# A change to a kernel

A Trainium2 kernel in Tile. Each change is traced through the code before it is run; then its result is given, and at the end why.

## The inputs

From the reference program:

~~~python
D_MODEL = 1024
BATCH = 1
SEQ = 1024
DEPTH = 1
CHUNK = 64
Q_BLOCK = 128
SB_HEADS = 16
SB_HEAD_DIM = D_MODEL // SB_HEADS
SB_WIDTH = SB_HEADS * SB_HEAD_DIM
CONV_WIDTH = D_MODEL
CONV_K = 3
N_BRANCH = 2
FFN_HIDDEN = -(-8 * D_MODEL // (3 * 256)) * 256
IN_WIDTH = 3 * SB_WIDTH + 3 * CONV_WIDTH + N_BRANCH * D_MODEL
EPS = 1e-6
kernel_name = "stickbreak_shortconv_griffin_adaln_block"
_drawn_inputs = setup_inputs
def setup_inputs(seed: int = 0) -> dict:
    key = jax.random.key(seed)
    ks = jax.random.split(key, 18)
    f32 = jnp.float32
    def nrm(k, shape, fan_in):
        return jax.random.normal(k, shape, f32) * (fan_in ** -0.5)
    def gain(k, shape):
        return 1.0 + 0.02 * jax.random.normal(k, shape, f32)
    return {
        "x": jax.random.normal(ks[0], (BATCH, SEQ, D_MODEL), f32),
        "c": jax.random.normal(ks[1], (BATCH, D_MODEL), f32),
        "ada_w": nrm(ks[2], (DEPTH, D_MODEL, 6 * D_MODEL), D_MODEL),
        "ada_b": 0.02 * jax.random.normal(ks[3], (DEPTH, 6 * D_MODEL), f32),
        "ln1_g": gain(ks[4], (DEPTH, D_MODEL)),
        "w_in": nrm(ks[5], (DEPTH, D_MODEL, IN_WIDTH), D_MODEL),
        "q_norm_g": gain(ks[6], (DEPTH, SB_HEAD_DIM)),
        "k_norm_g": gain(ks[7], (DEPTH, SB_HEAD_DIM)),
        "conv_w": nrm(ks[8], (DEPTH, CONV_K, CONV_WIDTH), CONV_K),
        "w_branch_a": nrm(ks[9], (DEPTH, SB_WIDTH, D_MODEL), SB_WIDTH),
        "w_branch_b": nrm(ks[10], (DEPTH, CONV_WIDTH, D_MODEL), CONV_WIDTH),
        "w_out": nrm(ks[11], (DEPTH, D_MODEL, D_MODEL), D_MODEL),
        "ln2_g": gain(ks[12], (DEPTH, D_MODEL)),
        "w_ffn_gate": nrm(ks[13], (DEPTH, D_MODEL, FFN_HIDDEN), D_MODEL),
        "w_ffn_up": nrm(ks[14], (DEPTH, D_MODEL, FFN_HIDDEN), D_MODEL),
        "w_ffn_down": nrm(ks[15], (DEPTH, FFN_HIDDEN, D_MODEL), FFN_HIDDEN),
    }
def setup_inputs(seed=0):
    import zlib
    import numpy as np
    out = dict(_drawn_inputs(seed))
    spreads = {}
    factors = {'ln1_g': 2.738, 'q_norm_g': 8.0, 'k_norm_g': 8.0, 'ln2_g': 5.273}
    for name, (base, spread) in spreads.items():
        noise = np.random.default_rng([zlib.crc32(name.encode()), seed]).standard_normal(out[name].shape)
        drawn = base * np.exp(spread * noise) if base else spread * noise
        out[name] = __import__('jax').numpy.asarray(drawn.astype(out[name].dtype))
    for name, factor in factors.items():
        out[name] = (out[name] * factor).astype(out[name].dtype)
    return out
~~~

## The kernel

This version passes the check below. Parts that the changes do not touch are left out, as marked.

~~~python
from contextlib import ExitStack
import numpy as np
import concourse.bass as bass
import concourse.tile as tile
from concourse import mybir
from concourse.masks import make_identity
F32 = mybir.dt.float32
F32R = mybir.dt.float32r
AF = mybir.ActivationFunctionType
ALU = mybir.AluOpType
AX = mybir.AxisListType
PSUM = bass.MemoryType.PSUM
DRAM = bass.MemoryType.DRAM
P = 128
T = 1024
D = 1024
KT = D // P
H = 16
# ... lines 19 to 23 left out
def block_kernel(tc, x, x_t, cols, ada_1, ada_2, ada_row, w_q, w_kv, w_v1, w_cg, w_a, w_b, w_o, w_g, w_u, w_d, out):
    nc = tc.nc
    st = ExitStack()
    const = st.enter_context(tc.tile_pool(name="const", bufs=1, reuse_waits="tile"))
    bigp = st.enter_context(tc.tile_pool(name="bigp", bufs=1, reuse_waits="tile"))
    drp = st.enter_context(tc.tile_pool(name="drp", bufs=1, space=DRAM))
    uid = [0]
    def nm(s):
        uid[0] += 1
        return f"{s}_{uid[0]}"
    def big():
        return bigp.tile([P, KT, 512], F32R, tag="big", bufs=4, name=nm("big"))
    wps = [None, 0]
    def open_w(name, n):
        es = ExitStack()
        wps[:] = [es.enter_context(tc.tile_pool(name=name, bufs=1, reuse_waits="tile")), n]
        return es
    def load_w(src):
        wp, bufs = wps
        raw = gw.tile([P, 1024], F32, tag="raw", bufs=GR, name=nm("raw"))
        nc.sync.dma_start(raw, src)
        hi = wp.tile([P, 1024], F32R, tag="whi", bufs=bufs, name=nm("whi"))
        lo = wp.tile([P, 1024], F32R, tag="wlo", bufs=bufs, name=nm("wlo"))
        nc.scalar.activation(hi, raw, AF.Copy)
        nc.vector.tensor_tensor(out=lo, in0=raw, in1=hi.bitcast(F32), op=ALU.subtract)
        return hi, lo
    d_q = [drp.tile([KT, P, T], F32, name=f"d_q{e}") for e in range(2)]
    d_k = [drp.tile([KT, P, T], F32, name=f"d_k{e}") for e in range(2)]
    d_v = [drp.tile([T + 1, n], F32, name=f"d_v{n}_{e}") for e, n in enumerate((512, 256, 256))]
    d_yb = [[drp.tile([P, KT, 512], F32, name=f"d_yb{e}{n}") for n in range(2)] for e in range(2)]
    d_ya = [drp.tile([P, KT, 512], F32, name=f"d_ya{n}") for n in range(2)]
    d_sga = drp.tile([KT, P, T], F32, name="d_sga")
# ... lines 56 to 63 stand in the diff
    make_identity(nc, ident)
    mk = const.tile([P, D], F32, name="mk")
    nc.gpsimd.memset(mk, 0.0)
    nc.gpsimd.affine_select(out=mk[:, D - P:], in_=mk[:, D - P:], compare_op=ALU.is_ge, fill=1.0, base=-1,
                            pattern=[[-1, P]], channel_multiplier=1)
    one = const.tile([P, 1], F32, name="one")
    nc.vector.memset(one, 1.0)
    nc.scalar.activation(one, one, AF.Sigmoid)
    sel0 = const.tile([P, 30], F32, name="sel0")
    nc.vector.memset(sel0, 0.0)
    nc.vector.memset(sel0[:DH, 14:15], 1.0)
    nc.vector.memset(sel0[DH:, 15:16], 1.0)
    sel = const.tile([P, 30], F32R, name="sel")
    nc.scalar.activation(sel, sel0, AF.Copy)
    nhalf = const.tile([P, 8], F32, name="nhalf")
    nc.vector.memset(nhalf, -0.5)
    cst = const.tile([P, 98], F32, name="cst")
    nc.scalar.dma_start(cst, cols)
    ct, ln1, ln2 = cst[:, 0:8], cst[:, 8:16], cst[:, 16:24]
    acol = cst[:, 24:56].rearrange("p (m k) -> p m k", m=4)
    cw = cst[:, 56:80].rearrange("p (k t) -> p k t", k=8)
    qgc, kgc = cst[:, 80:81], cst[:, 81:82]
# ... lines 86 to 91 stand in the diff
    def rstd_of(ss, scale, pool, w, r=None, eng=nc.gpsimd):
        m = pool.tile([P, 8], F32, tag="rs_m", bufs=3, name=nm("rs_m"))
        if r is None:
            r = pool.tile([P, 8], F32, tag="rs_r", bufs=3, name=nm("rs_r"))[:, :w]
        eng.tensor_scalar(out=m[:, :w], in0=ss, scalar1=scale, scalar2=EPS, op0=ALU.mult, op1=ALU.add)
        nc.gpsimd.tensor_tensor(out=r, in0=m[:, :w], in1=nhalf[:, :w], op=ALU.pow)
        return r
    def half_prod(ps, w, fh, fl):
        wh = w[0].rearrange("p (k m) -> p k m", k=4)
        wl = w[1].rearrange("p (k m) -> p k m", k=4)
        for k in range(4):
            nc.tensor.matmul(ps, wh[:, k, :], fh[:, k, :], start=(k == 0), stop=False)
            nc.tensor.matmul(ps, wh[:, k, :], fl[:, k, :], start=False, stop=False)
            nc.tensor.matmul(ps, wl[:, k, :], fh[:, k, :], start=False, stop=(k == 3))
    def tt(eng, out, a, b, op):
        eng.tensor_tensor(out=out, in0=a, in1=b, op=op)
    psA = ExitStack()
    pps = psA.enter_context(tc.tile_pool(name="psA", bufs=1, space=PSUM, reuse_waits="tile"))
    def ps_pj():
        return pps.tile([P, 512], F32, tag="pj", bufs=6, name=nm("pj"))
    def ps_tr():
        return pps.tile([P, 512], F32, tag="tr", bufs=2, name=nm("tr"))
    md = ps_pj()
    GR, NG, GS, GS2 = 2, 2, 4, 3
    gws = ExitStack()
    gw = gws.enter_context(tc.tile_pool(name="wpl", bufs=1, reuse_waits="tile"))
# ... lines 118 to 128 left out
    xp = sx.enter_context(tc.tile_pool(name="phx", bufs=1, side="right", reuse_waits="tile"))
    sa_ = ExitStack()
    adp = sa_.enter_context(tc.tile_pool(name="adp", bufs=1, side="right", reuse_waits="tile"))
    i0 = len(nc.cur_bb.bb.instructions)
    s1 = ExitStack()
    sp = s1.enter_context(tc.tile_pool(name="start", bufs=1, reuse_waits="tile"))
    xts = xp.tile([P, KT, T], F32, name="xts")
    def xt(k, n=None):
        ns = slice(0, T) if n is None else slice(n * 512, n * 512 + 512)
        return xts[:, k, ns]
    xqs = [bigp.tile([P, 4, D], F32, tag="big", bufs=4, name=nm("xq")) for n in range(2)]
# ... lines 140 to 155 left out
    def load_wq(qt):
        wp, bufs = wps
        raw = gw.tile([P, 1024], F32, tag="raw", bufs=GR, name=nm("raw"))
        nc.sync.dma_start(raw, w_kv[qt // 4, qt % 4])
        hi = wp.tile([P, 1024], F32R, tag="whi", bufs=bufs, name=nm("whi"))
        lo = wp.tile([P, 1024], F32R, tag="wlo", bufs=bufs, name=nm("wlo"))
# ... lines 162 to 164 left out
    def split_hi(k):
        cs = slice(k % 2 * 512, k % 2 * 512 + 512)
        nc.scalar.activation(wq[k // 2][0][:, cs], wraw[k // 2][:, cs], AF.Copy)
    def split_lo(k):
        cs = slice(k % 2 * 512, k % 2 * 512 + 512)
        hi, lo = wq[k // 2]
        nc.vector.tensor_tensor(out=lo[:, cs], in0=wraw[k // 2][:, cs], in1=hi[:, cs].bitcast(F32), op=ALU.subtract)
    def split_w(q):
        hi, lo = wq[q]
# ... lines 174 to 212 left out
    def norm_x(k, *n):
        src = xt(k, *n)
        nc.vector.scalar_tensor_tensor(out=src, in0=src, scalar=a1[:, k:k + 1],
                                       in1=rsp[n[0]] if n else rs, op0=ALU.mult, op1=ALU.mult)
    def make_hi(k, n):
        src = xt(k, n)
        nc.scalar.activation(hh[n][:, k, :], src, AF.Identity, bias=mod[:, 0, k:k + 1])
    def make_lo(k, n):
        src = xt(k, n)
        nc.vector.scalar_tensor_tensor(out=hl[n][:, k, :], in0=src, scalar=mod[:, 0, k:k + 1],
                                       in1=hh[n][:, k, :].bitcast(F32), op0=ALU.add, op1=ALU.subtract)
    def mm_tok(ps, i, w, k0, k1, parts=(0, 1, 2)):
        n, t0 = i // 4, (i % 4) * P
        for k in range(k0, k1):
            wh = w[k // 2][0][:, (k % 2) * 512:(k % 2) * 512 + 512]
            wl = w[k // 2][1][:, (k % 2) * 512:(k % 2) * 512 + 512]
            sh = hh[n][:, k, t0:t0 + P]
            sl = hl[n][:, k, t0:t0 + P]
# ... lines 231 to 278 left out
    s2 = ExitStack()
    ap = s2.enter_context(tc.tile_pool(name="pha", bufs=1, reuse_waits="tile"))
    s2b = ExitStack()
    mp = s2b.enter_context(tc.tile_pool(name="phm", bufs=1, side="right", reuse_waits="tile"))
# ... lines 283 to 309 left out
    def finish_k(ps, i, ch):
        sq = gw.tile([P, 512], F32, tag="wlo", bufs=GS, name=nm("qsq"))
        nc.scalar.activation(sq, ps, AF.Square)
        ss = ap.tile([P, 8], F32, tag="qss", bufs=3, name=nm("qss"))
# ... lines 314 to 320 left out
        tr = ps_tr()
# ... lines 322 to 324 left out
        hi, lo = hl_[:, 0], hl_[:, 1]
        nc.scalar.activation(hi, tr, AF.Identity, scale=kgc)
# ... lines 327 to 337 left out
    tails = []
# ... lines 339 to 369 left out
    ftp = ftx.enter_context(tc.tile_pool(name="phft", bufs=1, side="right", reuse_waits="tile"))
# ... lines 371 to 375 left out
    def g_raw(src):
        raw = gw.tile([P, 1024], F32, tag="raw", bufs=GR, name=nm("raw"))
        last_raw[0] = nc.sync.dma_start(raw, src)
        return raw
    last_raw = [None]
    split_at = [gw]
    def g_split(src):
        split_at.append(split_at.pop(0))
        hi, lo = (split_at[0].tile([P, 512], F32R, tag=t_, bufs=GS if split_at[0] is gw else GS2, name=nm(t_))
# ... lines 385 to 390 left out
        ps = g_bank()
# ... lines 392 to 397 left out
    pre = {}
    def first_two(g):
        sec, j = gates[g]
        raw = g_raw(w_of(sec, j))
        return g_prod(g_split(raw[:, :512]), 0), g_prod(g_split(raw[:, 512:]), 1)
    for g in range(NG):
        pre[g] = first_two(g)
# ... lines 405 to 407 left out
    def two_raw(g):
        sec, j = gates[g]
        return g_raw(w_of(sec, j)), g_raw(w_of(sec, j + 4))
    s2.close()
    sw.close()
    sg_ = ExitStack()
    gp = sg_.enter_context(tc.tile_pool(name="phg1", bufs=1, reuse_waits="tile"))
    split_at.append(gp)
# ... lines 416 to 419 left out
    def g_big():
        return gp.tile([P, T + 2], F32, tag="uu", bufs=2, name=nm("uu"))
    def mods_later():
        csb, cab = g_big()[:, :D], gp.tile([P, D], F32, tag="tr", bufs=2, name=nm("cab"))
        nad = 0
        nc.scalar.dma_start(cab, ada_row[0:1, :].broadcast_to([P, D]))
        nc.scalar.activation(csb, cab, AF.Sigmoid)
        tt(nc.vector, cab, cab, csb, ALU.mult)
        yield
        for q, sec in enumerate(SECS):
            ms = gp.tile([P, 8], F32, tag="msum", bufs=2, name=nm("msum"))
            for k in range(KT):
                tag = ("uu", "sq", "uu", "sq", "tr")[nad % 5]
                ad = g_big()[:, :D] if tag == "uu" else gp.tile([P, D], F32, tag=tag, bufs=2, name=nm("ad"))
                nad += 1
                nc.scalar.dma_start(ad, ada_2[q, k])
                nc.vector.tensor_tensor_reduce(out=ad, in0=ad, in1=cab, scale=1.0, scalar=0.0, op0=ALU.mult,
                                               op1=ALU.add, accum_out=ms[:, k:k + 1])
# ... lines 438 to 456 stand in the diff
    ml = mods_later()
    uu = []
    nss = [0, 0]
    ccs = {}
    def g_tile():
        return gp.tile([P, 512], F32, tag="t", bufs=2, name=nm("gt"))
    def put_q(c, m, n):
        sq2, hl_ = (gp.tile([P, 2, 512], F32R, tag=t_, bufs=2, name=nm("gt")) for t_ in ("sq", "tr"))
        hi, lo, sh, sl = hl_[:, 0], hl_[:, 1], sq2[:, 0], sq2[:, 1]
        nc.scalar.activation(hi, c, AF.Identity, scale=qgc)
        nc.vector.scalar_tensor_tensor(out=lo, in0=c, scalar=qgc, in1=hi.bitcast(F32), op0=ALU.mult, op1=ALU.subtract)
        nc.scalar.activation(c, c, AF.Square)
        nc.scalar.activation(sh, c, AF.Copy)
        tt(nc.vector, sl, c, sh.bitcast(F32), ALU.subtract)
        for e, t in ((0, hi), (1, lo)):
            nc.scalar.dma_start(d_q[e][m, :, n * 512:(n + 1) * 512], t.bitcast(F32))
        pmm.append((m, n, sh, sl))
    def sum_q(m, n, *sq):
        for t in sq:
            nc.tensor.matmul(ssq[n], sel[:, 14 - 2 * m:30 - 2 * m], t, start=(nss[n] == 0), stop=(nss[n] == 15))
            nss[n] += 1
    def end_q():
        ss = [g_tile()[:H] for n in range(2)]
        for n in range(2):
            nc.scalar.activation(ss[n], ssq[n], AF.Copy)
        yield
        tr = g_bank()
        for i in range(8):
            nc.tensor.transpose(tr[:, i * H:(i + 1) * H], ss[i // 4][:, i % 4 * P:(i % 4 + 1) * P], ident[:H, :H])
        ms = gp.tile([P, 8, H], F32, name="ms16")
# ... lines 487 to 516 left out
    for g, (sec, j) in enumerate(gates):
        raw, raw2 = raws
        p1, p2 = pre[g] if g in pre else (g_prod(g_split(raw[:, :512]), 0), g_prod(g_split(raw[:, 512:]), 1))
        a11, a12, a21, a22 = raw[:, :512], raw[:, 512:], raw2[:, :512], raw2[:, 512:]
        s1, s2_, s3, s4 = (gp.tile([P, 512], F32, tag=f"ws{q}", bufs=1, name=nm("ws")) for q in range(4))
# ... lines 522 to 527 left out
        c11, c21, c12, c22 = (gp.tile([P, 512], F32, tag=f"c{q}", bufs=2, name=nm("c")) for q in range(4))
# ... lines 529 to 552 left out
        p6 = g_prod(g_split(s2_), 5)
# ... lines 554 to 584 left out
    pps = psB.enter_context(tc.tile_pool(name="psB", bufs=1, space=PSUM, reuse_waits="tile"))
    fpool = ExitStack()
    fp = fpool.enter_context(tc.tile_pool(name="phf", bufs=1, reuse_waits="tile"))
    fqpool = ExitStack()
    ptp = fqpool.enter_context(tc.tile_pool(name="php", bufs=1, side="right", reuse_waits="tile"))
    fq = fqpool.enter_context(tc.tile_pool(name="phg", bufs=1, side="right", reuse_waits="tile"))
    s3 = ExitStack()
    bp = s3.enter_context(tc.tile_pool(name="phb", bufs=1, reuse_waits="tile"))
    NPT = 5
    pts = [ptp.tile([P, D], F32, name=f"pt{j}") for j in range(NPT)]
    def att_load(h):
        pr, e0 = h // 2, (h % 2) * DH
        sqt = bp.tile([P, T], F32R, tag="sq", bufs=2, name=nm("sqt"))
# ... lines 598 to 604 left out
        if h % 2 == 0:
            d, c0 = (d_v[0], pr * P) if h < 8 else (d_v[1 + (h - 8) // 4], pr % 2 * P)
# ... lines 607 to 611 left out
    def att_dv(h):
# ... lines 613 to 616 left out
        vt = vts[h] = bp.tile([P, KT, P], F32R, tag="vt", bufs=2, name=nm("vt"))
# ... lines 618 to 624 left out
    def turn_vlast(e, vl):
        tr = pps.tile([P, 512], F32, tag="tr", bufs=NTR, name=nm("tr"))
# ... lines 627 to 656 left out
    def att_trans(h, i):
        pt, off = ptof.pop((h, i)), D - (i + 1) * P
        for b0 in range(0, i + 1, 4):
            nb = min(4, i + 1 - b0)
            key = (h, i // 2, b0 // 4)
            if key not in ats:
                ats[key] = (bp.tile([P, 4, 256], F32R, tag="ath", bufs=3, name=nm("ath")),
                            bp.tile([P, 4, 256], F32R, tag="atl", bufs=3, name=nm("atl")))
            th, tl = ats[key]
            tr = pps.tile([P, 512], F32, tag="tr", bufs=NTR, name=nm("tr"))
            for j in range(nb):
                nc.tensor.transpose(tr[:, j * P:(j + 1) * P], pt[:, off + (b0 + j) * P:off + (b0 + j + 1) * P], ident)
            c0 = (i % 2) * P
            src = tr[:, :nb * P].rearrange("p (j t) -> p j t", t=P)
# ... lines 671 to 674 left out
    def att_av(h, g):
        pr, e0 = h // 2, (h % 2) * DH
        vt = vts[h]
        o = pps.tile([P, 256], F32, tag="o", bufs=1, name=nm("o"))
        for j in range(2 * g + 2):
            c0 = P if j == 2 * g + 1 else 0
# ... lines 681 to 685 left out
        for e in range(2):
            nc.scalar.activation(tmp[:, e * P:(e + 1) * P], o[:DH, e * P:(e + 1) * P], AF.Identity,
                                 bias=vlast[:, h, 2 * g + e:2 * g + e + 1])
        nc.vector.tensor_tensor(out=yv, in0=o[DH:], in1=tmp, op=ALU.add)
        hf, c0 = g // 2, (g % 2) * 256
        nc.sync.dma_start(d_ya[hf][e0:e0 + DH, pr, c0:c0 + 256], yv)
        yield (2 * g + 2) * 0.22
    NZ, NTR, NPJ, DAV, KQ = 2, 3, 2, 3, 2
# ... lines 694 to 719 left out
    def load_ch(src):
        raw = g_raw(src)
        return g_split(raw[:, :512]), g_split(raw[:, 512:])
    def mm_ch(ps, w, ah, al, k0=0, k1=KT):
        for k in range(k0, k1):
            wh, wl = (v[:, (k % 4) * P:(k % 4 + 1) * P] for v in w[k // 4])
            rh_, rl_ = (a[k] if isinstance(a, list) else a[:, k, :] for a in (ah, al))
            nc.tensor.matmul(ps, wh, rh_, start=(k == 0), stop=False)
            nc.tensor.matmul(ps, wh, rl_, start=False, stop=False)
            nc.tensor.matmul(ps, wl, rh_, start=False, stop=(k == KT - 1))
    def fillers():
        for e in range(2):
            w = []
            for j in range(2):
                with tc.issue_after(lastld[0].ins) if e else ExitStack():
                    raw = g_raw(w_v1[e, j])
                w += [g_split(raw[:, :512]), g_split(raw[:, 512:])]
            for i in range(8):
                n, t0 = i // 4, (i % 4) * P
                ps = ps_f()[:, :256]
                for k in range(KT):
                    if k == 4:
                        yield 1.3
                    wh, wl = (v[:, (k % 2) * 256:(k % 2) * 256 + 256] for v in w[k // 2])
                    sh, sl = hh[n][:, k, t0:t0 + P], hl[n][:, k, t0:t0 + P]
# ... lines 745 to 813 left out
    while True:
        with tc.high_priority():
            ca_ = next(at_, None)
        if ca_ is None:
            break
        ta += ca_
        with tc.issue_after(lastz[0].ins):
            fill(min(ta * ratio, FILL - TAIL))
    fill(FILL - TAIL)
    with tc.issue_after(lastav[0].ins):
# ... lines 824 to 843 stand in the diff
    for n in range(2):
        for k in range(KT):
            yr = fp.tile([P, 512], F32, tag="yr", bufs=2, name=nm("yr"))
            nc.sync.dma_start(yr, d_ya[n][:, k, :])
            tag, bufs = slots[n * KT + k]
            ya2 = bp.tile([P, 2, 512], F32R, tag=tag, bufs=bufs, name=nm("ya"))
            h_, l_ = ya2[:, 0], ya2[:, 1]
            nc.scalar.activation(h_, yr, AF.Copy)
            tt(nc.vector, l_, yr, h_.bitcast(F32), ALU.subtract)
            yah[n][k], yal[n][k] = h_, l_
# ... lines 854 to 860 stand in the diff
            nc.sync.dma_start(sa, d_sga[m, :, n * 512:(n + 1) * 512])
            mb = fp.tile([P, 512], F32, tag="st", bufs=3, name=nm("mb"))
            nc.sync.dma_start(mb, d_mb[m, :, n * 512:(n + 1) * 512])
            ps = ps_f()
            mm_ch(ps, w, yah[n], yal[n])
            nc.vector.tensor_tensor(out=sa, in0=ps, in1=sa, op=ALU.mult)
            nc.vector.tensor_tensor(out=sa, in0=sa, in1=mb, op=ALU.add)
            if m == 0:
                mh[n] = big()
                mlo[n] = big()
            nc.scalar.activation(mh[n][:, m, :], sa, AF.Copy)
            nc.vector.tensor_tensor(out=mlo[n][:, m, :], in0=sa, in1=mh[n][:, m, :].bitcast(F32), op=ALU.subtract)
    s3.close()
    fpool.close()
    gws.close()
    psB.close()
    psD = ExitStack()
    pps = psD.enter_context(tc.tile_pool(name="psD", bufs=1, space=PSUM, reuse_waits="tile"))
    sw = ExitStack()
# ... lines 880 to 885 stand in the diff
        raw = wp.tile([P, 1024], F32, tag="raw", bufs=3, name=nm("raw"))
        nc.sync.dma_start(raw, src)
        return raw
    def split(src):
        hi = wp.tile([P, 512], F32R, tag="whi", bufs=9, name=nm("whi"))
        lo = wp.tile([P, 512], F32R, tag="wlo", bufs=9, name=nm("wlo"))
# ... lines 892 to 1006 stand in the diff
    th, tl = big(), big()
    rh[4], rh[5], rl[4], rl[5] = th[:, 4:8], th[:, 0:4], tl[:, 4:8], tl[:, 0:4]
# ... lines 1009 to 1034 stand in the diff
        p7 = bank()
        prod(p7, split(s3), 6)
        tt(nc.vector, c22, p7, c12, ALU.add)
        tt(nc.vector, c21, p7, c21, ALU.add)
        p3 = bank()
        prod(p3, split(s4), 2)
        tt(nc.vector, c12, p3, c12, ALU.add)
        p4 = bank()
        prod(p4, split(a22), 3)
        tt(nc.vector, c21, p4, c21, ALU.add)
        return c11, c12, c21, c22
    d_f = {(q, j): drp.tile([P, 1024], F32, name=f"d_f{q}_{j}") for q in range(7) for j in range(NJ)}
    def put_f(q, j, src):
        fs = cp.tile([P, 2, 512], F32R, tag="fs", bufs=3, name=nm("fs"))
        nc.scalar.activation(fs[:, 0], src, AF.Copy)
        tt(nc.vector, fs[:, 1], src, fs[:, 0].bitcast(F32), ALU.subtract)
        (nc.gpsimd if j == NJ - 1 else nc.scalar).dma_start(d_f[q, j], fs.rearrange("p a t -> p (a t)").bitcast(F32))
    for j in range(NJ):
        gate = strassen(j, 0, w_g)
        for o in gate:
            nc.scalar.activation(o, o, AF.Silu)
        up = strassen(j, 1, w_u)
        f11, f12, f21, f22 = gate
        for o, u in zip(gate, up):
            tt(nc.vector, o, u, o, ALU.mult)
        feng = nc.vector if j == NJ - 1 else nc.gpsimd
        put_f(0, j, f11)
        put_f(1, j, f21)
        fa, fb = ct("fa", 1), ct("fb", 1)
        tt(feng, fa, f12, f22, ALU.add)
        tt(feng, fb, fa, f11, ALU.subtract)
        put_f(5, j, fb)
        put_f(4, j, fa)
        tt(feng, fb, f21, fb, ALU.subtract)
        tt(feng, fa, f11, f12, ALU.subtract)
        put_f(6, j, fa)
# ... lines 1071 to 1076 stand in the diff
    wd = [bigp.tile([P, 4, 1024], F32, tag="big", bufs=4, name=nm("wd")) for n in range(4)]
    wd = [w_[:, n, :] for w_ in wd for n in range(4)] + [e2.tile([P, 1024], F32, name=nm("wdx")) for n in range(2 * NJ - 16)]
    def get_f(q, j):
        f = e2.tile([P, 2, 512], F32R, tag="f", bufs=6, name=nm("f"))
        last_f[0] = nc.sync.dma_start(f.rearrange("p a t -> p (a t)").bitcast(F32), d_f[q, j])
        return f
    last_f = [None]
    ftiles = {}
    def load_wd(ht, ch):
        cs = slice(ch * 512, ch * 512 + 512)
        nc.sync.dma_start(wd[ht][:, cs], w_d[ht * P:(ht + 1) * P, cs])
    for ht in range(NJ):
# ... lines 1089 to 1105 stand in the diff
            f = ftiles.pop((q, j)) if (q, j) in ftiles else get_f(q, j)
            if q in (1, 2, 5):
                with tc.issue_after(last_f[0].ins):
                    load_wd(j if q == 5 else NJ + j, 0 if q == 1 else 1)
            w = split(rhs(j))
            if last and j >= NJ - 4:
                held.append((j, f, w))
                continue
            for t in ts:
                mm(t, j, f, w)
        for t in ts:
# ... lines 1117 to 1140 stand in the diff
        finish(pb[t], u2t[t], 0, t, 0)
    def r_t2(j):
        t2 = e2.tile([P, 512], F32, tag="t2", bufs=2, name=nm("t2"))
        tt(nc.vector, R1[j][:, c1], R1[j][:, c1], R0[j][:, c1], ALU.subtract)
        tt(nc.vector, t2, R1[j][:, c1], R0[j][:, c0], ALU.add)
        return t2
    def r_t1(j):
        tt(nc.vector, R0[j][:, c1], R0[j][:, c1], R0[j][:, c0], ALU.subtract)
        return R0[j][:, c1]
    def r_t3(j):
        tt(nc.vector, R0[j][:, c0], R0[j][:, c0], R1[j][:, c1], ALU.add)
        return R1[j][:, c1]
    def r_t4(j):
        tt(nc.vector, R1[j][:, c0], R1[j][:, c0], R0[j][:, c0], ALU.subtract)
        return R1[j][:, c0]
    p3 = [e2.tile([P, 512], F32, name=f"p3{t}") for t in range(4)]
    pa = [bank() for t in range(4)]
    down(pa, 2, lambda j: R1[j][:, c1])
    for t in range(4):
        nc.scalar.activation(p3[t], pa[t], AF.Copy)
    pb = [bank() for t in range(4)]
    down(pb, 5, r_t2)
    for t in range(4):
        tt(nc.vector, u2t[t], pb[t], u2t[t], ALU.add)
    pa = [bank() for t in range(4)]
    down(pa, 4, r_t1)
    for t in range(4):
        tt(nc.vector, vt[t], pa[t], u2t[t], ALU.add)
        finish(p3[t], vt[t], 0, t, 1)
    pb = [bank() for t in range(4)]
    down(pb, 6, r_t3)
    for t in range(4):
        finish(pb[t], vt[t], 1, t, 1)
        tt(nc.vector, u2t[t], pb[t], u2t[t], ALU.add)
    pa = [bank() for t in range(4)]
    pa = {t: b for t, b in zip((0, 1, 2, 3, 7), pa + [bank()])}
# ... lines 1177 to 1192 stand in the diff
    st.close()
def kernel(x, c, ada_w, ada_b, ln1_g, w_in, q_norm_g, k_norm_g, conv_w,
           w_branch_a, w_branch_b, w_out, ln2_g, w_ffn_gate, w_ffn_up, w_ffn_down):
    import concourse.bacc as bacc
    from concourse.bass_utils import run_bass_kernel_spmd
    def cc(a):
        return np.ascontiguousarray(np.asarray(a))
    def tcols(w):
        return cc(np.asarray(w).reshape(KT, P, -1, P).transpose(2, 1, 0, 3).reshape(-1, P, KT * P))
    def rows(w):
        return cc(np.asarray(w).reshape(4, 2, P, -1, 512).transpose(3, 0, 2, 1, 4).reshape(-1, 4, P, 1024))
    wi = np.asarray(w_in)[0]
    aw = np.asarray(ada_w)[0].reshape(KT, P, 6, KT, P)
    ab = np.asarray(ada_b)[0].reshape(6, D)
    col = lambda v: cc(np.asarray(v).reshape(KT, P).T)
    consts = np.concatenate([
        col(np.asarray(c)[0]), col(np.asarray(ln1_g)[0]), col(np.asarray(ln2_g)[0]),
        ab[[0, 1, 3, 4]].reshape(4 * KT, P).T,
        np.asarray(conv_w)[0].reshape(3, KT, P).transpose(2, 1, 0).reshape(P, 3 * KT),
        np.tile(np.asarray(q_norm_g)[0], 2).reshape(P, 1), np.tile(np.asarray(k_norm_g)[0], 2).reshape(P, 1),
        ab[[2, 5]].reshape(2 * KT, P).T], axis=1)
    arrays = {
        "cols": cc(consts),
        "x": cc(np.asarray(x)[0]),
        "x_t": cc(np.asarray(x)[0].T.reshape(KT, P, T)),
        "ada_1": cc(aw[:, :, :2].transpose(3, 4, 2, 0, 1).reshape(KT, P, 2, D)),
        "ada_2": cc(aw[:, :, SECS].transpose(2, 3, 4, 0, 1).reshape(4, KT, P, D)),
        "ada_row": cc(np.asarray(c)),
        "w_q": tcols(wi[:, :D]),
        "w_kv": rows(np.concatenate([wi[:, 2 * D:2 * D + 512], wi[:, D:2 * D]], axis=1)),
        "w_v1": cc(wi[:, 2 * D + 512:3 * D].reshape(2, 4, P, 2, 256).transpose(3, 0, 2, 1, 4).reshape(2, 2, P, 1024)),
# ... lines 1224 to 1230 stand in the diff
    }
    nc = bacc.Bacc("TRN2", target_bir_lowering=False, num_devices=1)
# ... lines 1233 to 1240 stand in the diff
~~~

## The check

Each version is built for the chip and then run in the instruction-level simulator with its race detector on. The run must end, and the outputs must be finite and agree with the reference within bounds. A version can fail by a data race, a semaphore race, a deadlock, NaN or inf, wrong values, a read of memory that it has not written, or a refusal by the build. The simulator fills memory that was never written with NaN and refuses most reads of bytes that still belong to an earlier tile. Tile gives a tile its slot at its first write; tiles of one tag take their slots in the order in which the code first writes them, while other ready work may be reordered; a deadlock over slots is found when the kernel is built. The race detector takes semaphore waits and drains, with what follows from them, as order. Queue order serves between TensorE's matmuls and transposes, except in the row-tile case below; on another engine it does not order a compute instruction's write after an earlier compute instruction's read, whatever the distance. It also counts as data races, when nothing orders them, two engines on one PSUM bank and 32-partition quadrant, reads included; two matmuls from different row tiles of one tiling mode into one bank and quadrant; and two Pool instructions in which different Q7 cores both read or both write the same 16 partitions, the cores being counted from each operand's start partition. A wait on an engine's compute instruction covers its earlier compute instructions. Most reads of SBUF or PSUM bytes last written under another tensor's name are refused, padding included.

## Change 1, to the kernel above

~~~diff
--- before.py
+++ after.py
@@ -56,8 +56,7 @@
     d_sgb = drp.tile([KT, P, T], F32, name="d_sgb")
     d_y = drp.tile([KT, P, T], F32, name="d_y")
     d_mb = drp.tile([KT, P, T], F32, name="d_mb")
-    d_g = [drp.tile([P, D], F32, name=f"d_g{e}") for e in range(2)]
-    d_x1 = drp.tile([KT, P, D], F32, name="d_x1")
+    d_x1 = drp.tile([KT, P, T], F32, name="d_x1")
     d_t = {q: drp.tile([P, 2, 4, 512], F32, name=f"d_t{q}") for q in (6, 3, 5, 4)}
     d_h = [drp.tile([P, 4, 512], F32, name=f"d_h{e}") for e in range(2)]
     ident = const.tile([P, P], F32, name="dm")
@@ -86,6 +85,9 @@
     gcol = cst[:, 82:98].rearrange("p (m k) -> p m k", m=2)
     nc.vector.tensor_scalar(out=qgc, in0=qgc, scalar1=0.125, scalar2=None, op0=ALU.mult)
     mod = const.tile([P, 4, 8], F32, name="mod")
+    gmod = const.tile([P, 2, 8], F32, name="gmod")
+    onec = const.tile([P, 1], F32, name="onec")
+    nc.vector.memset(onec, 1.0)
     rqs = ExitStack()
     rqp = rqs.enter_context(tc.tile_pool(name="rqp", bufs=1, side="right", reuse_waits="tile"))
     rq = rqp.tile([P, 2, 8, H], F32, name="rq")
@@ -438,19 +440,8 @@
                 yield
             if sec in (3, 4):
                 tt(nc.vector, mod[:, sec - 1], ms, acol[:, sec - 1], ALU.add)
-                continue
-            e = 0 if sec == 2 else 1
-            tt(nc.vector, ms, ms, gcol[:, e], ALU.add)
-            yield
-            gb_ = g_big()[:, :D]
-            for n in range(2):
-                ps = g_ss()
-                for i in range(4):
-                    nc.tensor.matmul(ps[:, i * P:(i + 1) * P], ms[:, 4 * n + i:4 * n + i + 1].broadcast_to([P, P]), ident,
-                                     start=True, stop=True)
-                nc.scalar.activation(gb_[:, n * 512:(n + 1) * 512], ps, AF.Copy)
-            nc.scalar.dma_start(d_g[e], gb_)
-            yield
+            else:
+                tt(nc.vector, gmod[:, sec // 3], ms, gcol[:, sec // 3], ALU.add)
     def g_ss():
         return ps_tr()
     ssq = [g_ss()[:H] for n in range(2)]
@@ -824,20 +815,18 @@
         for _ in fl:
             pass
     fqpool.close()
-    swx = ExitStack()
-    wx = swx.enter_context(tc.tile_pool(name="wpx", bufs=1, side="right", reuse_waits="tile"))
-    w_pre = []
-    def preload_wo():
-        for j in range(2):
-            raw = wx.tile([P, 1024], F32, tag="raw", bufs=1, name=nm("raw"))
-            cn = 1024 - 512 * j
-            nc.sync.dma_start(raw[:, :cn], w_o[0, j, :, :cn])
-            for k in range(2 - j):
-                hi = wx.tile([P, 512], F32R, tag="whi", bufs=3, name=nm("whi"))
-                lo = wx.tile([P, 512], F32R, tag="wlo", bufs=3, name=nm("wlo"))
-                nc.scalar.activation(hi, raw[:, k * 512:(k + 1) * 512], AF.Copy)
-                nc.vector.tensor_tensor(out=lo, in0=raw[:, k * 512:(k + 1) * 512], in1=hi.bitcast(F32), op=ALU.subtract)
-                w_pre.append((hi, lo))
+    rqs.close()
+    scp = ExitStack()
+    cpa = scp.enter_context(tc.tile_pool(name="phca", bufs=1, side="right", reuse_waits="tile"))
+    wo = []
+    def split_wo(raw, pool, bufs, tags=("whi", "wlo", "whi", "wlo")):
+        for c in range(2):
+            hi = pool.tile([P, 512], F32R, tag=tags[2 * c], bufs=bufs, name=nm("whi"))
+            lo = pool.tile([P, 512], F32R, tag=tags[2 * c + 1], bufs=bufs, name=nm("wlo"))
+            src = raw[:, c * 512:(c + 1) * 512]
+            nc.scalar.activation(hi, src, AF.Copy)
+            tt(nc.vector, lo, src, hi.bitcast(F32), ALU.subtract)
+            wo.append((hi, lo))
     slots = [("va", 1), ("vb", 1), ("skl", 2), ("sq", 2), ("skh", 2), ("vt", 2), ("skl", 2), ("sq", 2), ("skh", 2),
              ("ath", 3), ("atl", 3), ("ath", 3), ("atl", 3), ("ath", 3), ("atl", 3), ("vt", 2)]
     yah, yal = ([[None] * KT for n in range(2)] for e in range(2))
@@ -854,7 +843,7 @@
     mh, mlo = [None] * 2, [None] * 2
     for m in range(KT):
         if m == KT - 1:
-            preload_wo()
+            split_wo(g_raw(w_o[0]), cpa, 1, ("c00", "c10", "c01", "c11"))
         w = load_ch(w_a[m])
         for n in range(2):
             sa = fp.tile([P, 512], F32, tag="sgi", bufs=2, name=nm("sgi"))
@@ -880,6 +869,8 @@
     wp = sw.enter_context(tc.tile_pool(name="wpd", bufs=1, reuse_waits="tile"))
     s6 = ExitStack()
     dp = s6.enter_context(tc.tile_pool(name="phd", bufs=1, reuse_waits="tile"))
+    s5 = ExitStack()
+    hp = s5.enter_context(tc.tile_pool(name="phh", bufs=1, side="right", reuse_waits="tile"))
     def bank():
         return pps.tile([P, 512], F32, tag="e", bufs=8, name=nm("e"))
     def load_raw(src):
@@ -892,115 +883,88 @@
         nc.scalar.activation(hi, src, AF.Copy)
         nc.vector.tensor_tensor(out=lo, in0=src, in1=hi.bitcast(F32), op=ALU.subtract)
         return hi, lo
-    g1b = dp.tile([P, D], F32, name="g1b")
-    nc.scalar.dma_start(g1b, d_g[0])
+    def tail_raw(m):
+        raw = wp.tile([P, 1024], F32, tag="raw", bufs=3, name=nm("raw"))
+        nc.sync.dma_start(raw, w_o[m])
+        return raw
     a2 = const.tile([P, 8], F32, name="a2")
     nc.vector.scalar_tensor_tensor(out=a2, in0=mod[:, 3, :], scalar=1.0, in1=ln2, op0=ALU.add, op1=ALU.mult)
-    def split_big(dh, dl, src):
-        for k in range(0, src.shape[1], 2):
-            nc.scalar.activation(dh[:, k:k + 2], src[:, k:k + 2], AF.Copy)
-            tt(nc.vector, dl[:, k:k + 2], src[:, k:k + 2], dh[:, k:k + 2].bitcast(F32), ALU.subtract)
-    def norm2_tail(i, xn):
-        n, t0 = i // 4, (i % 4) * P
-        for g in range(2):
-            tr = bank()
-            for j in range(4):
-                nc.tensor.transpose(tr[:, j * P:(j + 1) * P], xn[:, (4 * g + j) * P:(4 * g + j + 1) * P], ident)
-            for j in range(4):
-                k = 4 * g + j
-                o, s = h2b[g][n][:, j, t0:t0 + P], tr[:, j * P:(j + 1) * P]
-                if j % 2:
-                    nc.vector.tensor_scalar(out=o, in0=s, scalar1=a2[:, k:k + 1], scalar2=mod[:, 2, k:k + 1],
-                                            op0=ALU.mult, op1=ALU.add)
-                else:
-                    nc.scalar.activation(o, s, AF.Identity, scale=a2[:, k:k + 1], bias=mod[:, 2, k:k + 1])
-        if n:
-            b = lambda e, m: h2b[e][m][:, :, t0:t0 + P]
-            nc.gpsimd.tensor_tensor(out=b(0, 1), in0=b(0, 1), in1=b(0, 0), op=ALU.subtract)
-            nc.gpsimd.tensor_tensor(out=t2f[:, :, t0:t0 + P], in0=b(1, 1), in1=b(0, 1), op=ALU.subtract)
-    tails = []
-    for ch in range(2):
-        w = [] if ch else list(w_pre)
-        for j in range(len(w) // 2, 4):
-            raw = load_raw(w_o[ch, j])
-            w += [split(raw[:, c * 512:(c + 1) * 512]) for c in range(len(w) % 2, 2)]
-        if ch == 1:
-            swx.close()
-            rqs.close()
-            s5 = ExitStack()
-            hp = s5.enter_context(tc.tile_pool(name="phh", bufs=1, side="right", reuse_waits="tile"))
-            h2t = {q: hp.tile([P, 4, 512], F32, name=f"h2b{q}") for q in ("01", "11", "t2", "00", "10")}
-            h2b = [[h2t[f"{e}{n}"] for n in range(2)] for e in range(2)]
-            t2f = h2t["t2"]
-        cs = slice(ch * 512, ch * 512 + 512)
-        for i in range(8):
-            n, t0 = i // 4, (i % 4) * P
-            xi = dp.tile([P, 512], F32, tag="xr", bufs=3, name=nm("xr"))
-            nc.scalar.dma_start(xi, x[i * P:(i + 1) * P, cs])
-            ps = bank()
-            for k in range(KT):
-                nc.tensor.matmul(ps, mh[n][:, k, t0:t0 + P], w[k][0], start=(k == 0), stop=False)
-                nc.tensor.matmul(ps, mh[n][:, k, t0:t0 + P], w[k][1], start=False, stop=False)
-                nc.tensor.matmul(ps, mlo[n][:, k, t0:t0 + P], w[k][0], start=False, stop=(k == KT - 1))
-            tm = dp.tile([P, 512], F32, tag="tm", bufs=2, name=nm("tm"))
-            nc.vector.tensor_tensor(out=tm, in0=ps, in1=g1b[:, cs], op=ALU.mult)
-            if ch == 0:
-                nc.vector.tensor_tensor(out=tm, in0=tm, in1=xi, op=ALU.add)
-                nc.scalar.dma_start(d_x1[i, :, cs], tm)
-                continue
-            x1 = dp.tile([P, D], F32, tag="x1", bufs=2, name=nm("x1"))
-            nc.scalar.dma_start(x1[:, :512], d_x1[i, :, :512])
-            nc.vector.tensor_tensor(out=x1[:, cs], in0=tm, in1=xi, op=ALU.add)
-            nc.scalar.dma_start(d_x1[i, :, cs], x1[:, cs])
-            ss = dp.tile([P, 1], F32, tag="ss", bufs=3, name=nm("ss"))
-            xn = dp.tile([P, D], F32, tag="xn", bufs=2, name=nm("xn"))
-            nc.scalar.activation(xn, x1, AF.Square, accum_out=ss)
-            r = rstd_of(ss, 1.0 / D, dp, 1)
-            nc.scalar.activation(xn, x1, AF.Copy, scale=r[:, 0:1])
-            if tails:
-                norm2_tail(*tails.pop())
-            tails.append((i, xn))
-            if i == 4:
-                bh, bl = big(), big()
-            if i == 5:
-                for e in range(2):
-                    split_big(bh[:, 4 * e:4 * e + 4], bl[:, 4 * e:4 * e + 4], h2b[e][0])
+    dsh2 = const.tile([P, 4], F32, name="dsh2")
+    tt(nc.vector, dsh2, mod[:, 2, 4:8], mod[:, 2, 0:4], ALU.subtract)
+    xb = [[hp.tile([P, 4, 512], F32, name=f"xb{e}{n}") for n in range(2)] for e in range(2)]
+    acc = [None, None]
+    def wo_tile(m, n):
+        xi = dp.tile([P, 512], F32, tag="xr", bufs=2, name=nm("xr"))
+        ns = slice(n * 512, n * 512 + 512)
+        nc.scalar.dma_start(xi, x_t[m, :, ns])
+        ps = bank()
+        mm_ch(ps, wo[2 * m:2 * m + 2], mh[n], mlo[n])
+        x1 = xb[m // 4][n][:, m % 4, :]
+        nc.vector.scalar_tensor_tensor(out=x1, in0=ps, scalar=gmod[:, 0, m:m + 1], in1=xi, op0=ALU.mult, op1=ALU.add)
+        nc.scalar.dma_start(d_x1[m, :, ns], x1)
+        if m == 0:
+            acc[n] = dp.tile([P, 512], F32, tag="acc", bufs=2, name=nm("acc"))
+            nc.scalar.activation(acc[n], x1, AF.Square)
+            return
+        sq = dp.tile([P, 512], F32, tag="sq", bufs=2, name=nm("sq"))
+        nc.scalar.activation(sq, x1, AF.Square)
+        if m < KT - 1:
+            tt(nc.gpsimd, acc[n], acc[n], sq, ALU.add)
+            return
+        ss = bank()
+        for i in range(4):
+            nc.tensor.matmul(ss[:, i:i + 1], acc[n][:, i * P:(i + 1) * P], onec, start=True, stop=False)
+            nc.tensor.matmul(ss[:, i:i + 1], sq[:, i * P:(i + 1) * P], onec, start=False, stop=True)
+        r = rstd_of(ss[:, :4], 1.0 / D, dp, 4, eng=nc.vector)
+        rb = bank()
+        for i in range(4):
+            nc.tensor.matmul(rb[:, i * P:(i + 1) * P], r[:, i:i + 1].broadcast_to([P, P]), ident, start=True, stop=True)
+        return rb
+    def norm2(m, n, rb):
+        x1 = xb[m // 4][n][:, m % 4, :]
+        nc.vector.scalar_tensor_tensor(out=x1, in0=x1, scalar=a2[:, m:m + 1], in1=rb, op0=ALU.mult, op1=ALU.mult)
+        return x1
+    def split_b(hi, lo, m, x1):
+        nc.scalar.activation(hi, x1, AF.Identity, bias=mod[:, 2, m:m + 1])
+        nc.vector.scalar_tensor_tensor(out=lo, in0=x1, scalar=mod[:, 2, m:m + 1], in1=hi.bitcast(F32), op0=ALU.add,
+                                       op1=ALU.subtract)
+    for m in range(KT):
+        if m:
+            if m < 7:
+                raw = tail_raw(m)
+                wo += [split(raw[:, c * 512:(c + 1) * 512]) for c in range(2)] if m < 5 else []
+                if m >= 5:
+                    split_wo(raw, dp, 6)
+            else:
+                split_wo(tail_raw(m), dp, 6)
+        rb = wo_tile(m, 0)
+    bh, bl = big(), big()
     rh = [bh[:, 0:4], bh[:, 4:8], None, None, None, None, None]
     rl = [bl[:, 0:4], bl[:, 4:8], None, None, None, None, None]
     NJ = NH // 2
     def prod(ps, w, q):
         half_prod(ps, w, rh[q], rl[q])
-    pre = {}
-    for key, src in (((0, 0), w_g), ((0, 1), w_u), ((1, 0), w_g)):
-        raw = load_raw(src[key[0]])
-        ps = bank()
-        prod(ps, split(raw[:, :512]), 0)
-        p2 = bank()
+    def load_pair(j, src):
+        return load_raw(src[j]), load_raw(src[j + NJ])
+    for m in range(KT):
+        rb1 = wo_tile(m, 1)
+        split_b(bh[:, m], bl[:, m], m, norm2(m, 0, rb))
+    PRE = [(0, 0), (0, 1), (1, 0)]
+    held, pre = {}, {}
+    def ctile(tag, pool=None):
+        return (pool or cp).tile([P, 512], F32, tag=tag, bufs=1, name=nm(tag))
+    for g, (j, e) in enumerate(PRE):
+        raw = load_raw((w_g, w_u)[e][j])
+        p1, p2 = bank(), bank()
+        prod(p1, split(raw[:, :512]), 0)
         prod(p2, split(raw[:, 512:]), 1)
-        if tails:
-            norm2_tail(*tails.pop())
-        pre[key] = (ps, p2)
-    def wsum(j, e, src, eng):
-        raw = load_raw(src[j])
-        a11, a12 = raw[:, :512], raw[:, 512:]
-        if (j, e) in pre:
-            p1, p2 = pre[j, e]
+        if g < 2:
+            c11, c21 = ctile(f"c0{e}", cpa), ctile(f"c1{e}", cpa)
+            nc.scalar.activation(c21, p1, AF.Copy)
+            tt(nc.vector, c11, p2, c21, ALU.add)
+            pre[j, e] = (c11, c21)
         else:
-            p1, p2 = bank(), bank()
-            prod(p1, split(a11), 0)
-            prod(p2, split(a12), 1)
-        raw2 = load_raw(src[j + NJ])
-        a21, a22 = raw2[:, :512], raw2[:, 512:]
-        if (j, e) == (0, 0):
-            s1, s2, s3, s4 = a21, wp.tile([P, 512], F32, name="s2"), a11, a12
-        else:
-            s1, s2, s3, s4 = (cp.tile([P, 512], F32, tag=f"ws{q}", bufs=1, name=nm("ws")) for q in range(4))
-        tt(eng, s3, a11, a21, ALU.subtract)
-        tt(eng, s2, a22, s3, ALU.subtract)
-        tt(eng, s1, a21, a22, ALU.add)
-        tt(eng, s4, a12, s2, ALU.subtract)
-        return p1, p2, s1, s2, s3, s4, a22
-    first = wsum(0, 0, w_g, nc.vector)
+            pre[j, e] = (p1, p2)
     s6.close()
     s6 = ExitStack()
     ep = s6.enter_context(tc.tile_pool(name="phe", bufs=1, reuse_waits="tile"))
@@ -1009,26 +973,57 @@
     for q in (6, 2, 3):
         rh[q] = ep.tile([P, 4, 512], F32R, name=f"rh{q}")
         rl[q] = ep.tile([P, 4, 512], F32R, name=f"rl{q}")
-    split_big(rh[5], rl[5], t2f)
-    split_big(rh[4], rl[4], h2b[0][1])
-    nc.gpsimd.tensor_tensor(out=h2b[0][0], in0=t2f, in1=h2b[0][0], op=ALU.subtract)
-    split_big(rh[2], rl[2], h2b[1][1])
-    split_big(rh[6], rl[6], h2b[0][0])
-    nc.vector.tensor_tensor(out=h2b[1][0], in0=h2b[1][0], in1=t2f, op=ALU.subtract)
-    split_big(rh[3], rl[3], h2b[1][0])
+    def split_f(q, j, x1):
+        nc.scalar.activation(rh[q][:, j], x1, AF.Copy)
+        tt(nc.vector, rl[q][:, j], x1, rh[q][:, j].bitcast(F32), ALU.subtract)
+    for j in range(4):
+        split_b(rh[2][:, j], rl[2][:, j], 4 + j, norm2(4 + j, 1, rb1))
+    stt = nc.vector.scalar_tensor_tensor
+    xs = lambda e, n, j: xb[e][n][:, j]
+    for j in range(4):
+        b01 = norm2(j, 1, rb1)
+        stt(out=xs(1, 1, j), in0=xs(1, 1, j), scalar=dsh2[:, j:j + 1], in1=b01, op0=ALU.add, op1=ALU.subtract)
+        tt(nc.gpsimd, b01, b01, xs(0, 0, j), ALU.subtract)
+        stt(out=xs(0, 0, j), in0=xs(0, 0, j), scalar=mod[:, 2, j:j + 1], in1=xs(1, 1, j), op0=ALU.add, op1=ALU.add)
+        split_f(5, j, xs(0, 0, j))
+    for j in range(4):
+        split_f(4, j, xs(0, 1, j))
+    for j in range(4):
+        split_f(6, j, xs(1, 1, j))
+    for j in range(4):
+        stt(out=xs(1, 0, j), in0=xs(1, 0, j), scalar=mod[:, 2, 4 + j:5 + j], in1=xs(0, 0, j), op0=ALU.add, op1=ALU.subtract)
+        split_f(3, j, xs(1, 0, j))
     s5.close()
     s7 = ExitStack()
     cp = s7.enter_context(tc.tile_pool(name="phc2", bufs=1, side="right", reuse_waits="tile"))
     def ct(tag, bufs):
         return cp.tile([P, 512], F32, tag=tag, bufs=bufs, name=nm(tag))
     def strassen(j, e, src):
-        p1, p2, s1, s2, s3, s4, a22 = first if (j, e) == (0, 0) else wsum(j, e, src, nc.gpsimd)
-        c11, c21, c12, c22 = (ct(f"c{q}{e}", 1) for q in range(4))
-        nc.scalar.activation(c11, p1, AF.Copy)
+        raw = load_raw(src[j])
+        a11, a12 = raw[:, :512], raw[:, 512:]
+        if (j, e) in pre and j == 0:
+            c11, c21 = pre[j, e]
+        else:
+            if (j, e) in pre:
+                p1, p2 = pre[j, e]
+            else:
+                p1, p2 = bank(), bank()
+                prod(p1, split(a11), 0)
+                prod(p2, split(a12), 1)
+            c11, c21 = (ctile(f"c{q}{e}", cpa) for q in range(2))
+            nc.scalar.activation(c21, p1, AF.Copy)
+            tt(nc.vector, c11, p2, c21, ALU.add)
+        raw2 = load_raw(src[j + NJ])
+        a21, a22 = raw2[:, :512], raw2[:, 512:]
+        s1, s2, s3, s4 = (ct(f"ws{q}", 1) for q in range(4))
+        tt(nc.gpsimd, s3, a11, a21, ALU.subtract)
+        tt(nc.gpsimd, s2, a22, s3, ALU.subtract)
+        tt(nc.gpsimd, s1, a21, a22, ALU.add)
+        tt(nc.gpsimd, s4, a12, s2, ALU.subtract)
+        c12, c22 = ct(f"c2{e}", 1), ct(f"c3{e}", 1)
         p6 = bank()
         prod(p6, split(s2), 5)
-        tt(nc.vector, c21, p6, c11, ALU.add)
-        tt(nc.vector, c11, p2, c11, ALU.add)
+        tt(nc.vector, c21, p6, c21, ALU.add)
         p5 = bank()
         prod(p5, split(s1), 4)
         tt(nc.vector, c12, p5, c21, ALU.add)
@@ -1071,6 +1066,7 @@
         put_f(2, j, fb)
         put_f(3, j, f22)
     s7.close()
+    scp.close()
     s6.close()
     s8 = ExitStack()
     e2 = s8.enter_context(tc.tile_pool(name="phe2", bufs=1, reuse_waits="tile"))
@@ -1089,17 +1085,16 @@
         load_wd(ht, 0)
         if ht < 7:
             ftiles[0, ht] = get_f(0, ht)
-    g2b = e2.tile([P, D], F32, name="g2b")
     u2t = [e2.tile([P, 512], F32, name=f"u2t{t}") for t in range(4)]
     vt = [e2.tile([P, 512], F32, name=f"vt{t}") for t in range(4)]
     def down(ps, q, rhs, last=False):
         def mm(t, j, f, w):
-            sh, sl = f[:, 0, t % 4 * P:(t % 4 + 1) * P], f[:, 1, t % 4 * P:(t % 4 + 1) * P]
             c = slice(0, 512) if len(ps) == 4 or t < 3 else slice(t // 4 * 256, t // 4 * 256 + 256)
             o = ps[t][:, :c.stop - c.start]
-            nc.tensor.matmul(o, sh, w[0][:, c], start=(j == 0), stop=False)
-            nc.tensor.matmul(o, sh, w[1][:, c], start=False, stop=False)
-            nc.tensor.matmul(o, sl, w[0][:, c], start=False, stop=(j == NJ - 1))
+            wh, wl = (v[:, t % 4 * P:(t % 4 + 1) * P] for v in w)
+            nc.tensor.matmul(o, wh, f[:, 0, c], start=(j == 0), stop=False)
+            nc.tensor.matmul(o, wh, f[:, 1, c], start=False, stop=False)
+            nc.tensor.matmul(o, wl, f[:, 0, c], start=False, stop=(j == NJ - 1))
         ts = range(4) if len(ps) == 4 else (0, 1, 2, 3, 7)
         held = []
         for j in range(NJ):
@@ -1117,24 +1112,21 @@
             for j, f, w in held:
                 mm(t, j, f, w)
     def finish(src, add, n, t, ch):
-        cs = slice(ch * 512, ch * 512 + 512)
-        i = 4 * n + t
+        ns = slice(n * 512, n * 512 + 512)
+        i = 4 * ch + t
         xo = e2.tile([P, 512], F32, tag="xo", bufs=2, name=nm("xo"))
         with tc.issue_after(last_f[0].ins):
-            nc.sync.dma_start(xo, d_x1[i, :, cs])
+            nc.sync.dma_start(xo, d_x1[i, :, ns])
         o = e2.tile([P, 512], F32, tag="o", bufs=2, name=nm("o"))
         tt(nc.vector, o, src, add, ALU.add)
-        tt(nc.vector, o, o, g2b[:, cs], ALU.mult)
-        tt(nc.gpsimd, o, o, xo, ALU.add)
-        nc.sync.dma_start(out[i * P:(i + 1) * P, cs], o)
+        nc.vector.scalar_tensor_tensor(out=o, in0=o, scalar=gmod[:, 1, i:i + 1], in1=xo, op0=ALU.mult, op1=ALU.add)
+        nc.sync.dma_start(out[i * P:(i + 1) * P, ns], o)
     R0, R1 = wd[:NJ], wd[NJ:]
     c0, c1 = slice(0, 512), slice(512, 1024)
     pa = [bank() for t in range(4)]
     down(pa, 0, lambda j: R0[j][:, c0])
     for t in range(4):
         nc.scalar.activation(u2t[t], pa[t], AF.Copy)
-    with tc.issue_after(last_f[0].ins):
-        nc.sync.dma_start(g2b, d_g[1])
     pb = [bank() for t in range(4)]
     down(pb, 1, lambda j: R1[j][:, c0])
     for t in range(4):
@@ -1177,16 +1169,15 @@
     for t in range(4):
         xo = e2.tile([P, 512], F32, tag="xo", bufs=2, name=nm("xo"))
         with tc.issue_after(last_f[0].ins):
-            nc.sync.dma_start(xo, d_x1[4 + t, :, :512])
-        tt(nc.gpsimd, u2t[t], u2t[t], g2b[:, :512], ALU.mult)
-        tt(nc.gpsimd, u2t[t], u2t[t], xo, ALU.add)
+            nc.sync.dma_start(xo, d_x1[t, :, 512:])
+        nc.vector.scalar_tensor_tensor(out=u2t[t], in0=u2t[t], scalar=gmod[:, 1, t:t + 1], in1=xo, op0=ALU.mult, op1=ALU.add)
     down(pa, 3, r_t4, last=True)
     for t in range(4):
         for e, c, ps in ((nc.sync, slice(0, 256), pa[3]), (nc.scalar, slice(256, 512), pa[7])) if t == 3 else (
                 (nc.sync, slice(0, 512), pa[t]),):
-            tt(nc.vector, vt[t][:, c], ps[:, :c.stop - c.start], g2b[:, c], ALU.mult)
-            tt(nc.vector, vt[t][:, c], vt[t][:, c], u2t[t][:, c], ALU.add)
-            e.dma_start(out[(4 + t) * P:(5 + t) * P, c], vt[t][:, c])
+            nc.vector.scalar_tensor_tensor(out=vt[t][:, c], in0=ps[:, :c.stop - c.start], scalar=gmod[:, 1, t:t + 1],
+                                           in1=u2t[t][:, c], op0=ALU.mult, op1=ALU.add)
+            e.dma_start(out[t * P:(t + 1) * P, 512 + c.start:512 + c.stop], vt[t][:, c])
     s8.close()
     sw.close()
     psD.close()
@@ -1224,7 +1215,7 @@
         "w_cg": tcols(wi[:, 3 * D:]).reshape(5, KT, P, 1024),
         "w_a": tcols(np.asarray(w_branch_a)[0]),
         "w_b": tcols(np.asarray(w_branch_b)[0]),
-        "w_o": rows(np.asarray(w_out)[0]),
+        "w_o": tcols(np.asarray(w_out)[0]),
         "w_g": tcols(np.asarray(w_ffn_gate)[0]),
         "w_u": tcols(np.asarray(w_ffn_up)[0]),
         "w_d": cc(np.asarray(w_ffn_down)[0]),
@@ -1233,8 +1224,8 @@
     aps = {}
     for n, a in arrays.items():
         aps[n] = nc.dram_tensor(n, a.shape, mybir.dt.from_np(a.dtype), kind="ExternalInput").ap()
-    aps["out"] = nc.dram_tensor("out", (T, D), F32, kind="ExternalOutput").ap()
+    aps["out"] = nc.dram_tensor("out", (D, T), F32, kind="ExternalOutput").ap()
     with tile.TileContext(nc, schedule_with_timeline_sim=True) as tc:
         block_kernel(tc, **aps)
     r = run_bass_kernel_spmd(nc, [arrays], core_ids=[0])
-    return r.results[0]["out"].reshape(1, T, D)
+    return r.results[0]["out"].T.reshape(1, T, D)
~~~

### Trace

1. The hunks in order:
 - `d_g` is dropped and `d_x1` becomes `[KT, P, T]`.
 - `gmod` [P,2,8] and `onec` [P,1] join `const`.
 - `mods_later` writes `gmod` instead of broadcasting through PSUM and DRAM.
 - `wpx` is replaced by `cpa` (right side), and `rqs.close()` moves up.
 - `split_wo` fills tags c00, c10, c01, c11.
 - The w_o stage becomes feature-major: `xb` in `hp`; tags xr, acc, sq, whi, wlo in `dp`.
 - The norm, the Strassen operands, and c11/c21 in `strassen` are rewritten.
 - `down` swaps operands, `finish` and the last block use `gmod`, and `w_o` uses `tcols`.
 - `out` becomes (D, T) and is transposed on the host.

2. `gmod[:, sec // 3]`: sec 2 gives 0 and sec 5 gives 1, matching `gcol` = `ab[[2, 5]]`. Column k, partition p is feature 128k+p, as `ada_2[q, k]` delivers it. Both halves are written before any reader in program order. Four yields disappear; the consumer of `ml` is in left-out lines, so nothing is decided from it.

3. Does closing `rqs` early break stack order or free live data? The old code closed `swx` and then `rqs`, with nothing else closed on the right after `fqpool`, so `rqp` is on top. The printed lines after this point do not read `rq`. Then `cpa`, `hp`, close `hp`, `cp`, close `cp`, close `cpa`: last in, first out.

4. Weights. `tcols(w_out)` gives w_o[m] = [P, 8 x 128], with k outer. `split_wo` makes two (hi, lo) pairs of 4 k's each; `mm_ch` reads `w[k // 4]` at `(k % 4) * P`. List length: m=0 gives 2, m=1..4 give 8 (wp whi has 9 slots), m=5,6,7 give 6 (dp has 6 slots). At m=7 `wo[14:16]` exists. No slot is asked for twice while held: the PRE splits are written after `wo_tile(m, 1)` in code order and wait only for matmuls that do not depend on them.

5. Are c00..c11 with bufs=1 a slot cycle? wo[0], wo[1] hold all four until `wo_tile(0, 1)`. PRE (0,0) writes c10 and c00 and PRE (0,1) writes c11 and c01, later in code. `strassen(1, 0)` takes c10/c00 after the j=0 `put_f` calls. Each predecessor finishes without its successor. `ctile` evaluates `pool or cp` with a pool given, so the later-defined `cp` is not needed.

6. `wo_tile(0,0)`: stationary w [K,128 features], moving `mh[0][:, k, :]` of 512 tokens, so ps is features x tokens. `x1 = ps*gmod + xi` has one PSUM input, on VectorE, and xi is `x_t[m]` in the same layout. x1 goes to `d_x1[m, :, ns]`; the later in-place norm overwrites x1, and this write after the DMA's read is ordered by Tile's dependency tracking.

7. The sum of squares. m=0 writes acc by ScalarE, m=1..6 add by Pool (SBUF only, partitions 0..127 throughout), and m=7 leaves sq separate. In `ss`, column i gets start=True with acc, then start=False with sq. Does column 1's start destroy column 0? The Trainium skill's PSUM page states that such a first matmul clears bits over the bank, not data, and column 0's group is finished, so its sum stays. All 4 columns read by VectorE are written. The pow runs on Pool from the SBUF tile `m`; `r` is SBUF.

8. `rb`: lhsT[k, m] = r[k], rhs = ident, so out[m, n] = r[n] for token 128i+n. That is the per-token rstd on every feature partition, all 512 columns written. The bank `rb` stays through the n=1 loop. Held banks peak at rb1 plus p1, p2 of (1,0): 3 of 8. Every other bank drains by itself.

9. `big` slots: four are held by mh and mlo. `bh`, `bl` are first written in `split_b(bh[:, 0], ...)`, after every n=0 product, and take the two slots of mh[0], mlo[0]. `th`, `tl` follow after `wo_tile(7, 1)`. No cycle.

10. Strassen operands, h = b + shift, e = feature half, n = token half. Old: rh4 = h01-h00, rh5 = h11-h01+h00, rh6 = h11-h01, rh3 = h10-rh5, rh2 = h11. New: rh2 = b11+shift, taken before b11 changes. xs(1,1) = b11+dsh2-b01 = h11-h01. b01 minus b00 = h01-h00. xs(0,0) = b00+shift+xs(1,1) = rh5. xs(1,0) = b10+shift-rh5 = rh3. For j=0 and j=3 the columns are mod 0/4 and 3/7, matching `dsh2`. Pool reads b00 before VectorE overwrites it; this cross-engine pair lies in one tile's tracked accesses.

11. c11/c21: the old code had c21 = p6+p1 and c11 = p1+p2. Now c21 = p1, c11 = p2+c21, then c21 += p6. Same values, and c11 is formed before c21 changes. `raw` is reloaded for j=0, so s3 reads real bytes.

12. Space. The tail: big 64, wp 48, dp 36, cpa 8, hp 32 = 188 KiB plus small tiles. With `ep`: 64+48+48+8+32 = 200 KiB against the old 64+50+48+40 = 202. The 2 KiB saved exceeds `gmod`, `onec`, `dsh2`, even padded. With `cp`: ws 8, c2/c3 8, fa/fb 4, fs 12, plus cpa 8 = 40 KiB, as before.

13. `down`: out = sum of w[hid, feature] f[hid, token], the transpose of the old block. t picks 128 features from w; c picks tokens. In the last call t=3 covers tokens 0:256 and t=7 covers 256:512, both with feature tile 3, width 256. `finish` uses i = 4*ch+t and tokens ns: calls (0,·,0), (0,·,1), (1,·,1). The last block, token half 1 and features 0..511, writes `out[t*P:..., 512 + c.start:...]` and reads `d_x1[t, :, 512:]`. All four quadrants of (D, T) are covered once. The `held` path keeps 4 f of 6 and 4 w of 9.

14. Removed waits: the `d_g` round trip is gone with both of its readers, g1b and g2b; neither name remains. New VectorE operands are SBUF or a single PSUM input, all starting at partition 0. Host `.T.reshape(1, T, D)` restores the order.

15. Weighing: no fault followed from a step. The riskiest new access is the in-place rewriting of `xb` across VectorE, Pool, ScalarE and the `d_x1` DMA. It closes because every access goes through the same pool tiles in code order. The remaining doubt is the unseen consumer of `ml`. The forecast is a pass.

Verdict before the run: it passes the check (chance of passing: 85 in 100).

### Result

The version passed the check. It also gave the right result on a Trainium2 chip.

## Why change 1 passed

A near version was refused by the build:

~~~text
ValueError: Not enough space for pool "phe" with 48 kb per partition, max_allocated=0 in MemoryType.SB. There was 38.28125 kb per partition left
  Pool allocated at kernel.py:976
  line 1236, in kernel: block_kernel(tc, **aps)
  line 1191, in block_kernel: st.close()
~~~

From that version to this one:

~~~diff
--- before.py
+++ after.py
@@ -819,15 +819,9 @@
     scp = ExitStack()
     cpa = scp.enter_context(tc.tile_pool(name="phca", bufs=1, side="right", reuse_waits="tile"))
-    swx = ExitStack()
-    wx = swx.enter_context(tc.tile_pool(name="wpx", bufs=1, side="right", reuse_waits="tile"))
     wo = []
-    def load_wo(m):
-        raw = wx.tile([P, 1024], F32, tag="raw", bufs=1, name=nm("raw"))
-        nc.sync.dma_start(raw, w_o[m])
-        return raw
-    def split_wo(raw, pool, bufs):
+    def split_wo(raw, pool, bufs, tags=("whi", "wlo", "whi", "wlo")):
         for c in range(2):
-            hi = pool.tile([P, 512], F32R, tag="whi", bufs=bufs, name=nm("whi"))
-            lo = pool.tile([P, 512], F32R, tag="wlo", bufs=bufs, name=nm("wlo"))
+            hi = pool.tile([P, 512], F32R, tag=tags[2 * c], bufs=bufs, name=nm("whi"))
+            lo = pool.tile([P, 512], F32R, tag=tags[2 * c + 1], bufs=bufs, name=nm("wlo"))
             src = raw[:, c * 512:(c + 1) * 512]
             nc.scalar.activation(hi, src, AF.Copy)
@@ -850,5 +844,5 @@
     for m in range(KT):
         if m == KT - 1:
-            split_wo(load_wo(0), wx, 2)
+            split_wo(g_raw(w_o[0]), cpa, 1, ("c00", "c10", "c01", "c11"))
         w = load_ch(w_a[m])
         for n in range(2):
@@ -1001,5 +995,4 @@
         split_f(3, j, xs(1, 0, j))
     s5.close()
-    swx.close()
     s7 = ExitStack()
     cp = s7.enter_context(tc.tile_pool(name="phc2", bufs=1, side="right", reuse_waits="tile"))
~~~

SBUF space at the opening of `phe` is where this change could most easily break. It is decided by the code's pool lifetimes and the builder's message.

Six [P,4,512] tiles (`rh`, `rl` for 6, 2, 3) need 6 x 8 = 48 KiB while `big` (64), `wpd` (48), `cpa` (8) and `hp` (32) are still open. That makes 200 KiB plus small constants, against about 208 usable in the Trainium skill's SBUF page.

The near version also kept `wpx` open: a 4 KiB `raw` and two slots each of `whi` and `wlo` at 2 KiB, 12 KiB in all. Its `swx.close()` came only after `s5.close()`, so `phe` found 38.28 KiB.

The passing line is `split_wo(g_raw(w_o[0]), cpa, 1, ("c00", "c10", "c01", "c11"))`. It takes raw from the already open `gw` and puts the four halves in the slots that later hold c11 and c21. Adding back 12 KiB gives 50.28, so 48 fits with 2.28 to spare.

The shared slots form no cycle. `ctile(f"c0{e}", cpa)` is first written after `wo_tile(0, 1)`, the last reader of `wo[0:2]`.

The trace in hindsight. The forecast was right. Step 12 decided it with 64+48+48+8+32 = 200 KiB against the old 202, and step 5 closed the tag sharing that makes that sum possible. Recounted, 48 for `wpd`, 36 for `dp`, 32 for `hp` and 40 for `cp` with `cpa` all hold. Step 12 formed no absolute total with the constants; the near message supplies it, a margin of 2.28 KiB. Step 2's "Both halves are written before any reader" rested on the left-out lines that drive `ml`; the pass in the check and on the chip settles that doubt.

To carry over. When a change moves or adds a pool whose close comes late, add up every pool open at the next large pool's opening, and check that reused one-slot tags have their last reader before the next writer.
